# A change to a kernel

A Trainium2 kernel in Tile for eight cores. Each change is traced through the code before it is run; then its result is given, and at the end why.

## The inputs

From the reference program:

~~~python
D_MODEL = 1024
BATCH = 1
SEQ = 256
DEPTH = 1
HG_HEADS = 4
HG_DK = 128
HG_DV = 128
HG_KEY_WIDTH = HG_HEADS * HG_DK
HG_WIDTH = HG_HEADS * HG_DV
HG_CHUNK = 64
MB_HEADS = 8
MB_DH = 64
MB_WIDTH = MB_HEADS * MB_DH
MB_BLOCK = 256
MB_TOPK = 3
MB_QCHUNK = 16
REL_BUCKETS = 32
REL_MAX_DIST = 128
N_GROUPS = 4
EXPERTS_PER_GROUP = 8
N_EXPERTS = N_GROUPS * EXPERTS_PER_GROUP
TOP_K = 2
EXPERT_HIDDEN = 512
MOE_BLOCK = 128
DN_ALPHA = (2.0 * DEPTH) ** 0.25
DN_BETA = (8.0 * DEPTH) ** -0.25
NORM_EPS = 1e-5
IN_SIZES = (HG_KEY_WIDTH, HG_KEY_WIDTH, HG_WIDTH, HG_WIDTH, MB_WIDTH, MB_WIDTH, MB_WIDTH, D_MODEL, D_MODEL)
IN_COLS = sum(IN_SIZES)
kernel_name = 'hybrid_hgrn2_moba_hmoe_block'
_drawn_inputs = setup_float32
def setup_float32(seed: int = 0) -> dict:
    key = jax.random.key(0)
    ks = jax.random.split(key, 20)
    f32 = jnp.float32
    L = DEPTH
    def normal(k, shape, std):
        return jax.random.normal(k, shape, f32) * std
    col_scale = jnp.concatenate([jnp.full((n,), s, f32) for n, s in
                                 zip(IN_SIZES, (1.0, 1.0, DN_BETA, 1.0, 1.0, 1.0, DN_BETA, 1.0, 1.0))])
    return {
        'x': normal(ks[0], (BATCH, SEQ, D_MODEL), 1.0),
        'w_in': normal(ks[1], (L, D_MODEL, IN_COLS), D_MODEL ** -0.5) * col_scale,
        'b_in': normal(ks[2], (L, IN_COLS), 0.02),
        'lb_logits': normal(ks[3], (L + 1, HG_KEY_WIDTH), 0.5),
        'hg_norm_g': 1.0 + normal(ks[4], (L, HG_WIDTH), 0.1),
        'rel_bias': normal(ks[5], (REL_BUCKETS, MB_HEADS), 0.5),
        'w_proj_a': normal(ks[6], (L, HG_WIDTH, D_MODEL), DN_BETA * HG_WIDTH ** -0.5),
        'w_proj_b': normal(ks[7], (L, MB_WIDTH, D_MODEL), DN_BETA * MB_WIDTH ** -0.5),
        'w_out': normal(ks[8], (L, D_MODEL, D_MODEL), DN_BETA * D_MODEL ** -0.5),
        'ln1_g': 1.0 + normal(ks[9], (L, D_MODEL), 0.1),
        'ln1_b': normal(ks[10], (L, D_MODEL), 0.02),
        'w_group': normal(ks[11], (L, D_MODEL, N_GROUPS), D_MODEL ** -0.5),
        'b_group': normal(ks[12], (L, N_GROUPS), 0.01),
        'w_expert': normal(ks[13], (L, D_MODEL, N_EXPERTS), D_MODEL ** -0.5),
        'b_expert': normal(ks[14], (L, N_EXPERTS), 0.01),
        'w_gate_up': normal(ks[15], (L, N_EXPERTS, D_MODEL, 2 * EXPERT_HIDDEN), D_MODEL ** -0.5),
        'w_down': normal(ks[16], (L, N_EXPERTS, EXPERT_HIDDEN, D_MODEL), DN_BETA * EXPERT_HIDDEN ** -0.5),
        'ln2_g': 1.0 + normal(ks[17], (L, D_MODEL), 0.1),
        'ln2_b': normal(ks[18], (L, D_MODEL), 0.02),
    }
def setup_float32(seed=0):
    import zlib
    import numpy as np
    out = dict(_drawn_inputs(seed))
    spreads = {}
    factors = {'b_in': 4.448,
     'lb_logits': 6.653,
     'hg_norm_g': 3.82,
     'rel_bias': 4.593,
     'b_group': 15.424,
     'b_expert': 22.48,
     'ln2_b': 2.925}
    for name, (base, spread) in spreads.items():
        noise = np.random.default_rng([zlib.crc32(name.encode()), seed]).standard_normal(out[name].shape)
        drawn = base * np.exp(spread * noise) if base else spread * noise
        out[name] = __import__('jax').numpy.asarray(drawn.astype(out[name].dtype))
    for name, factor in factors.items():
        out[name] = (out[name] * factor).astype(out[name].dtype)
    return out
def setup_inputs():
    return {k: jnp.asarray(v).astype(jnp.bfloat16) for k, v in setup_float32(0).items()}
~~~

## The kernel

This version passes the check below.

~~~python
import contextlib
import math
import ml_dtypes
import numpy as np
import concourse.bass as bass
from concourse import mybir
BF = mybir.dt.bfloat16
F32 = mybir.dt.float32
ALU = mybir.AluOpType
ACTF = mybir.ActivationFunctionType
AX = mybir.AxisListType
ALPHA = 2.0 ** 0.25
EPS = 1e-5
LEVELS = (64, 32, 16, 8, 4, 2, 1)
CAP = 64
DEPTH = 4
N0, N1, N2, N3 = 6, 7, 4, 3
N4 = 48 - N0 - N1 - N2 - N3
GROUPS = [list(range(8))]
def input_shard_spec():
    A = ("core_a", "core_b", "hbm")
    return {
        "w_gate_up": (None, A, None, None),
        "w_down": (None, A, None, None),
        "w_out": (None, A, None),
        "w_proj_a": (None, None, A),
        "w_proj_b": (None, None, A),
    }
def _bucket(d):
    if d < 16:
        return d
    v = np.float32(np.log(np.float32(d) / np.float32(16))) / np.float32(math.log(128 / 16)) * np.float32(16)
    return min(16 + int(np.float32(v)), 31)
def _tables():
    cols, off = [], {}
    def put(name, arr):
        off[name] = sum(c.shape[1] for c in cols)
        cols.append(arr.reshape(128, -1).astype(np.float32))
    mk = np.zeros((32, 6, 32))
    for l, h in enumerate(LEVELS[2:]):
        for s in range(32):
            for t in range(32):
                if s // (2 * h) == t // (2 * h) and s % (2 * h) < h <= t % (2 * h):
                    mk[s, l, t] = 1
    mk[:, 5, :] = np.eye(32)
    put("mask", np.tile(mk.reshape(32, 192), (4, 1)))
    sel = np.zeros((128, 2, 2, 16))
    for r in range(128):
        for ql in range(2):
            sel[r, ql, ql, r % 16] = 1
    put("sel", sel)
    st = np.zeros((128, 128))
    for m in range(128):
        for n in range(128):
            if m // 64 == n // 64 and m % 16 == n % 16:
                st[m, n] = 1.0 / 1024
    put("seltok", st)
    oh = np.zeros((128, 384))
    for i in range(384):
        if i >= 128:
            oh[_bucket(i - 128), i] = 1
        else:
            oh[32, i] = -1e30
    put("oh", oh[:, ::-1])
    rw = np.zeros((128, 128))
    for m in range(128):
        rw[m // 16, m] = 1
    put("rows", rw)
    return np.concatenate(cols, 1).astype(ml_dtypes.bfloat16), off
def kernel(tc, ins, outs):
    nc = tc.nc
    out = outs[0]
    V, S, G, T, Q = nc.vector, nc.scalar, nc.gpsimd, nc.tensor, nc.sync
    tab, off = _tables()
    NT = tab.shape[1]
    tab_d = nc.inline_tensor(tab, name="k_tab")
    SYNC = mybir.DependencyInfo(mybir.DependencyClass.Sync, mybir.DependencyReason.DATA)
    def dep(a, b, why):
        tc.add_manual_dep(a.ins, b.ins.name, SYNC, reason=why)
    with (
        tc.tile_pool(name="w", bufs=1) as wp,
        tc.tile_pool(name="s", bufs=1) as sp,
        tc.tile_pool(name="ps", bufs=8, space=bass.MemoryType.PSUM) as pp,
        tc.tile_pool(name="dr", bufs=1, space=bass.MemoryType.DRAM) as dp,
    ):
        def sb(name, shape, dt=F32, tag=None):
            return sp.tile(shape, dt, name=name, tag=tag or name)
        def psf(name):
            return pp.tile([128, 512], F32, name=name, tag="ps")
        def psb(name):
            return pp.tile([128, 1024], BF, name=name, tag="ps")
        with contextlib.ExitStack() as ctx:
            hgA = sb("hgA", [128, 8, 128], BF)
            mbA = sb("mbA", [128, 4, 256], BF)
            p1r = sb("p1r", [128, 2, 1024], BF)
            x1n = sb("x1n", [128, 8, 256], BF)
            cA = sb("cA", [128, 2, 32])
            p2r = sb("p2r", [128, 2, 1024], BF)
            x2n = sb("x2n", [128, 8, 256], BF)
            recvs = [hgA, mbA, p1r, x1n, cA, p2r, x2n]
            ctx.enter_context(tc.manual_schedule())
            cc = ctx.enter_context(tc.collective(replica_groups=GROUPS, shared_outs=[r[:] for r in recvs], sems=10))
            se = cc.sems
            def xchg(k, dst, src, **kw):
                inc = cc.remote_dma_broadcast_einops(dst, src, remote_sem=se[k], **kw)
                cc.wait_inc(se[k], inc, acquire=[dst])
            S.preload_act_table_set("natural_log_exp_and_others")
            x = sb("x", [128, 2, 1024], BF)
            cst = sb("cst", [128, NT], BF)
            wi = wp.tile([128, 8, 960], BF, name="wi")
            bi = sb("bi", [1, 960], BF)
            ones = sb("ones", [128, 512], BF)
            xsrc = ins["x"][0].rearrange("(a p) d -> p a d", p=128)
            win = ins["w_in"][0]
            loads = []
            def paced(o, i, lag=3):
                c = Q.dma_start(out=o, in_=i)
                if len(loads) >= lag:
                    dep(c, loads[-lag], "keep the queues short")
                loads.append(c)
            def load_t(eng, name, w):
                eng.dma_start(out=cst[:, off[name] : off[name] + w], in_=tab_d[:, off[name] : off[name] + w])
            wgu = wp.tile([128, 4, 8, 1024], BF, name="wgu")
            rows = wgu[0:1, 3].rearrange("o k n -> o (k n)")
            lbr, ngr_, bir = rows[:, 0:1024], rows[:, 1024:1536], rows[:, 1536:7168]
            rbf = sb("rbf", [33, 8], BF)
            G.memset(rbf[:], 1.0)
            S.dma_start(out=x[:, 0], in_=xsrc[:, 0])
            Q.dma_start(out=lbr.rearrange("o (s n) -> o s n", s=2), in_=ins["lb_logits"][:, :].unsqueeze(0))
            S.dma_start(out=x[:, 1], in_=xsrc[:, 1])
            Q.dma_start(out=bir, in_=ins["b_in"][0:1, :])
            pq = nc.sync.partition_id()
            S.dma_start(out=rbf[0:32, :], in_=ins["rel_bias"][:, :])
            S.dma_start(out=cst[0:33, off["oh"] : off["oh"] + 512], in_=tab_d[0:33, off["oh"] : off["oh"] + 512])
            S.dma_start(out=ngr_, in_=ins["hg_norm_g"][0:1, :])
            tms = sb("tms", [128, 128])
            G.iota(tms[:], pattern=[[1, 128]], base=0, channel_multiplier=-1, allow_small_or_imprecise_dtypes=True)
            V.memset(ones[:], 1.0)
            ident = sb("ident", [128, 128], BF)
            V.tensor_scalar(ident[:], tms[:], 0.0, None, ALU.is_equal)
            ident = ident[:]
            mown = sb("mown", [128, 8, 128], BF)
            V.tensor_scalar(mown[:, 7], tms[:], 0.0, None, ALU.is_ge)
            for l, h in enumerate(LEVELS):
                c_ = mown[:, 7].rearrange("p (n w) -> p n w", w=2 * h)
                V.tensor_tensor(out=mown[:, l].rearrange("p (n w) -> p n w", w=2 * h), in0=c_, in1=c_[:, :, h - 1 : h].broadcast_to([128, 64 // h, 2 * h]), op=ALU.not_equal)
            pv = nc.vector.partition_id()
            hv = pv // 2
            mprev = sb("mprev", [128, 128], BF)
            ltri = sb("ltri", [128, 128], BF)
            V.tensor_scalar(mprev[:], tms[:], 0.0, None, ALU.is_lt)
            V.tensor_scalar(ltri[:], tms[:], 0.0, None, ALU.is_gt)
            head = pq // 2
            segs, pos = {}, 0
            for name, base, n in (
                ("i", 1024 + head * 128, 128), ("f", 512 + head * 128, 128), ("g", 1536 + head * 128, 128),
                ("q", head * 128, 128), ("v", 3072 + pq * 64, 64), ("mq", 2048 + pq * 64, 64),
                ("mk", 2560 + pq * 64, 64), ("ga", 3584 + pq * 128, 128), ("gb", 4608 + pq * 128, 128),
            ):
                segs[name] = (pos, n, base)
                pos += n
            boff = {"q": 0, "f": 128, "i": 256, "g": 384, "mq": 512, "mk": 576, "v": 640, "ga": 704, "gb": 832}
            def load_w(name):
                p0, n, base = segs[name]
                paced(wi[:, :, p0 : p0 + n], win[:, bass.ds(base, n)].rearrange("(k p) n -> p k n", p=128))
            load_w("f")
            load_w("q")
            Asb = sb("Asb", [128, 128], BF)
            G.memset(Asb[:], 0.0)
            nhalf = sb("nhalf", [128, 1])
            G.memset(nhalf[:], -0.5)
            epsr = sb("epsr", [128, 2])
            G.memset(epsr[:, 0:1], 0.0)
            G.memset(epsr[:, 1:2], EPS)
            par = sb("par", [128, 2])
            G.iota(par[:], pattern=[[1, 2]], base=0, channel_multiplier=0, allow_small_or_imprecise_dtypes=True)
            onef = sb("onef", [1, 128])
            G.memset(onef[:], 1.0)
            lnr = sb("lnr", [8, 4, 256], BF)
            for n, nm_ in enumerate(("ln1_g", "ln1_b", "ln2_g", "ln2_b")):
                ap0 = ins[nm_][0:1, :]
                G.dma_start(out=lnr[:, n, :], in_=bass.AP(ap0.tensor, ap0.offset, [[0, 2], [256, 4], [1, 256]]))
            wr = sb("wr", [128, 4, 2, 36], BF)
            wrg = sb("wrg", [128, 4, 2, 4], BF)
            wre = sb("wre", [128, 4, 2, 32], BF)
            G.dma_start(out=wrg[:].rearrange("p q h e -> p q (h e)"), in_=ins["w_group"][0].rearrange("(q p h) e -> p q (h e)", q=4, h=2))
            G.dma_start(out=wre[:].rearrange("p q h e -> p q (h e)"), in_=ins["w_expert"][0].rearrange("(q p h) e -> p q (h e)", q=4, h=2))
            br = sb("br", [1, 36], BF)
            G.dma_start(out=br[:, 0:4], in_=ins["b_group"][0:1, :])
            G.dma_start(out=br[:, 4:36], in_=ins["b_expert"][0:1, :])
            load_w("mq")
            load_w("mk")
            load_w("i")
            load_w("v")
            load_w("g")
            load_w("ga")
            load_w("gb")
            wpa = wp.tile([128, 4, 128], BF, name="wpa")
            wpb = wp.tile([128, 4, 128], BF, name="wpb")
            wo = wp.tile([128, 1024], BF, name="wo")
            paced(wpa[:], ins["w_proj_a"][0].rearrange("(h p) n -> p h n", p=128))
            paced(wpb[:], ins["w_proj_b"][0].rearrange("(p j) n -> p j n", j=4))
            paced(wo[:], ins["w_out"][0])
            wd = wp.tile([128, 4, 4, 1024], BF, name="wd")
            chunks, parts = [], []
            for e in range(4):
                gu = ins["w_gate_up"][0, e].rearrange("(k p) n -> p k n", p=128)
                dn = ins["w_down"][0, e].rearrange("(k p) n -> p k n", p=128)
                for c in range(8):
                    parts.append((wgu[:, e, c], gu[:, c]))
                for c in range(4):
                    if e < 3:
                        parts.append((wd[:, e, c], dn[:, c]))
                    else:
                        k, n_ = slice(c % 2 * 2, c % 2 * 2 + 2), slice(c // 2 * 512, c // 2 * 512 + 512)
                        parts.append((wd[:, e, k, n_], dn[:, k, n_]))
            def stream(n, after=None):
                for i in range(n):
                    o, s_ = parts[len(chunks)]
                    c = Q.dma_start(out=o, in_=s_)
                    if i == 0 and after is not None:
                        dep(c, after, "leave the queues to the exchange")
                    prev = (loads + chunks)[-DEPTH]
                    dep(c, prev, "pace the weight stream")
                    chunks.append(c)
            stream(N0)
            jf = sb("jf", [128, 1])
            def warm(n):
                pw = psf("pwm")
                for _ in range(n):
                    T.matmul(pw[:], lhsT=ones[:, 0:128], rhs=ones[:], start=True, stop=True)
            warm(4)
            xT = sb("xT", [128, 8, 256], BF)
            def x_t(a):
                for kh in range(2):
                    pt_ = psb("xtp")
                    for k in range(4):
                        kk_ = 4 * kh + k
                        T.transpose(pt_[:, k * 128 : (k + 1) * 128], x[:, a, kk_ * 128 : (kk_ + 1) * 128], ident)
                    eng = V.tensor_copy if kh == 0 else S.copy
                    eng(xT[:, 4 * kh : 4 * kh + 4, a * 128 : (a + 1) * 128], pt_[:, 0:512].rearrange("p (k t) -> p k t", k=4))
            x_t(0)
            lbd = sb("lbd1", [1, 2, 128])
            l0 = lbr[:, bass.ds(hv * 128, 128)]
            l1 = lbr[:, bass.ds(hv * 128 + 512, 128)]
            V.tensor_tensor(out=lbd[:, 0], in0=l1, in1=l0, op=ALU.subtract)
            V.tensor_tensor(out=lbd[:, 1], in0=l0, in1=l1, op=ALU.subtract)
            V.tensor_scalar(lbd[:], lbd[:], 40.0, None, ALU.min)
            rbt = sb("rbt", [33, 1], BF)
            V.tensor_copy(rbt[:], rbf[:, bass.ds(pv, 1)])
            x_t(1)
            xO = sb("xO", [128, 8, 128], BF)
            V.tensor_copy(xO[:], xT[:, :, bass.ds((pv % 2) * 128, 128)])
            for b0, r0, n_, w_, d_ in ((0, 0, 4, 128, hv * 128), (512, 2048, 3, 64, pv * 64), (704, 3584, 2, 128, pv * 128)):
                src_ = bir[:, r0 : r0 + n_ * (512 if r0 < 3584 else 1024)].rearrange("o (s n) -> o s n", s=n_)
                V.tensor_copy(bi[0:1, b0 : b0 + n_ * w_].rearrange("o (s n) -> o s n", s=n_), src_[:, :, bass.ds(d_, w_)])
            V.tensor_copy(jf[:], par[:, bass.ds(pv % 2, 1)])
            ngr = sb("ngr", [1, 128], BF)
            V.tensor_copy(ngr[:], ngr_[:, bass.ds(hv * 128, 128)])
            def proj_tok(o, lhs, name):
                p0, n, _ = segs[name]
                for k in range(8):
                    T.matmul(o, lhsT=lhs[:, k], rhs=wi[:, k, p0 : p0 + n], start=(k == 0), stop=False)
                T.matmul(o, lhsT=ones[0:1, 0:128], rhs=bi[0:1, boff[name] : boff[name] + n], start=False, stop=True)
            def proj_col(o, rhs, name, ntok):
                p0, n, _ = segs[name]
                for k in range(8):
                    T.matmul(o, lhsT=wi[:, k, p0 : p0 + n], rhs=rhs[:, k], start=(k == 0), stop=False)
                T.matmul(o, lhsT=bi[0:1, boff[name] : boff[name] + n], rhs=ones[0:1, 0:ntok], start=False, stop=True)
            x0 = xT[:, :, 0:128]
            x1_ = xT[:, :, 128:256]
            def b2(ap, n):
                return ap.unsqueeze(1).broadcast_to([ap.shape[0], n, ap.shape[1]])
            def fl(ap):
                return ap.rearrange("p a b -> p (a b)")
            BIGE = float(2.0**62)
            S.activation(lbd[:], lbd[:], ACTF.Exp)
            S.activation(lbd[:], lbd[:], ACTF.Ln, bias=1.0)
            S.activation(lbd[:], lbd[:], ACTF.Exp, scale=-1.0)
            warm(1)
            pf = psf("pf")
            proj_tok(pf[:, 128:256], x0, "f")
            proj_tok(pf[:, 0:128], xO, "f")
            ef = sb("ef", [128, 2, 128])
            S.activation(fl(ef[:]), pf[:, 0:256], ACTF.Exp, scale=-1.0)
            V.tensor_scalar(ef[:], ef[:], BIGE, None, ALU.min)
            plb = psf("plb")
            T.matmul(plb[:, 0:256], lhsT=onef[:], rhs=fl(lbd[:]), start=True, stop=True)
            lb_ = plb[:, 0:128]
            oml = sb("oml", [128, 128])
            S.copy(oml[:], plb[:, 128:256])
            ohp = psf("ohp")
            o_ = off["oh"]
            T.matmul(ohp[:, 0:384], lhsT=rbt[:].broadcast_to([33, 128]), rhs=cst[0:33, o_ : o_ + 384], start=True, stop=True)
            png = psf("png")
            T.matmul(png[:, 0:128], lhsT=ones[0:1, 0:128], rhs=ngr[:], start=True, stop=True)
            L1 = sb("L1", [128, 2, 128])
            L2 = sb("L2", [128, 2, 128])
            tl = sb("tl", [128, 2, 128])
            V.tensor_tensor(out=tl[:], in0=ef[:], in1=b2(lb_, 2), op=ALU.mult)
            S.activation(L1[:], ef[:], ACTF.Ln, bias=1.0)
            S.activation(L2[:], tl[:], ACTF.Ln, bias=1.0)
            wrow = sb("wrow", [128, 384], BF)
            V.tensor_copy(wrow[:], ohp[:, 0:384])
            load_t(G, "mask", 192 + 64 + 128)
            tb = sb("tb", [128, 256], BF)
            w0 = wrow[0:1, :]
            G.dma_start(out=tb[:], in_=bass.AP(w0.tensor, w0.offset + 127, [[384, 1], [-1, 128], [1, 256]]))
            pqt = psf("pqt")
            proj_col(pqt[:, 0:128], xO, "q", 128)
            lf = sb("lf", [128, 2, 128])
            lhi = sb("lhi", [128, 2, 128], BF)
            llo = sb("llo", [128, 2, 128], BF)
            V.tensor_tensor(out=lf[:], in0=L2[:], in1=L1[:], op=ALU.subtract)
            V.tensor_copy(lhi[:], lf[:])
            V.tensor_tensor(out=llo[:], in0=lf[:], in1=lhi[:], op=ALU.subtract)
            rf = sb("rf", [128, 2, 128])
            S.activation(rf[:], L1[:], ACTF.Exp, scale=-1.0)
            G.tensor_tensor(out=ef[:], in0=ef[:], in1=b2(oml[:], 2), op=ALU.mult)
            xs = sb("xs", [128, 256], BF)
            xr4 = ins["x"][0].rearrange("(a s p) (q f) -> s a q p f", a=2, s=8, q=4)
            pg_ = nc.gpsimd.partition_id()
            for a in range(2):
                G.dma_start(out=xs[64 * a : 64 * a + 64, :], in_=xr4[bass.ds(pg_, 1), a][0])
            seltok = sb("seltok", [128, 128])
            G.tensor_copy(seltok[:], cst[:, off["seltok"] : off["seltok"] + 128])
            G.tensor_copy(wr[:, :, :, 0:4], wrg[:])
            G.tensor_copy(wr[:, :, :, 4:36], wre[:])
            iota = sb("iota", [128, CAP])
            G.iota(iota[:], pattern=[[1, CAP]], base=-1000, channel_multiplier=0, allow_small_or_imprecise_dtypes=True)
            eq = sb("eq", [128, 128])
            S.activation(eq[:], pqt[:, 0:128], ACTF.Exp, scale=-1.0)
            V.tensor_scalar(eq[:], eq[:], BIGE, None, ALU.min)
            S.activation(eq[:], eq[:], ACTF.Ln, bias=1.0)
            S.activation(eq[:], eq[:], ACTF.Exp, scale=-1.0)
            kb = sb("kb", [128, 2, 128], BF)
            V.tensor_tensor(out=kb[:], in0=ef[:], in1=rf[:], op=ALU.mult)
            qT = sb("qT", [128, 128], BF)
            V.tensor_tensor(out=qT[:], in0=pqt[:, 0:128], in1=eq[:], op=ALU.mult)
            pm = psf("pm")
            proj_col(pm[0:64, 0:256], xT, "mq", 256)
            E = sb("E", [128, 9, 128], BF)
            QE = sb("QE", [128, 8, 128], BF)
            KE = sb("KE", [128, 7, 128], BF)
            for hlf in (1, 0):
                pe = psf("pe")
                for src, st in ((lhi, True), (llo, False)):
                    T.matmul(pe[:], lhsT=src[:, 0], rhs=fl(mown[:, 4 * hlf : 4 * hlf + 4]), start=st, stop=not st)
                S.activation(fl(E[:, 4 * hlf : 4 * hlf + 4]), pe[:], ACTF.Exp)
                if hlf:
                    pk = psb("pk")
                    for a in range(2):
                        T.transpose(pk[:, a * 128 : (a + 1) * 128], kb[:, a], ident)
                    kT = sb("kT", [128, 2, 128], BF)
                    V.tensor_copy(fl(kT[:]), pk[:, 0:256])
            pe = psf("pe")
            for src, st in ((lhi, True), (llo, False)):
                T.matmul(pe[:, 0:128], lhsT=src[:, 1], rhs=mprev[:], start=st, stop=not st)
            S.activation(E[:, 8], pe[:, 0:128], ACTF.Exp)
            proj_col(pm[0:64, 256:512], xT, "mk", 256)
            V.tensor_tensor(out=QE[:, 4:8], in0=E[:, 4:8], in1=b2(qT[:], 4), op=ALU.mult)
            V.tensor_tensor(out=KE[:, 4:7], in0=E[:, 4:7], in1=b2(kT[:, 0], 3), op=ALU.mult)
            V.tensor_tensor(out=QE[:, 0:4], in0=E[:, 0:4], in1=b2(qT[:], 4), op=ALU.mult)
            V.tensor_tensor(out=KE[:, 0:4], in0=E[:, 0:4], in1=b2(kT[:, 0], 4), op=ALU.mult)
            KP = sb("KP", [128, 128], BF)
            V.tensor_tensor(out=KP[:], in0=E[:, 8], in1=kT[:, 1], op=ALU.mult)
            mq = sb("mq", [64, 256], BF)
            mk = sb("mk", [64, 256], BF)
            S.mul(mq[:], pm[0:64, 0:256], 0.125)
            S.copy(mk[:], pm[0:64, 256:512])
            pS = psf("pS")
            for b in range(4):
                sl = slice(32 * b, 32 * b + 32)
                for l in range(6):
                    kl = KE[:, 2 + l, sl] if l < 5 else kT[:, 0, sl]
                    ql = QE[:, 2 + l, sl] if l < 5 else qT[:, sl]
                    T.matmul(pS[sl, l * 32 : l * 32 + 32], lhsT=kl, rhs=ql, start=True, stop=True, tile_position=(0, 32 * b))
            pA = psf("pA")
            T.matmul(pA[:, 0:128], lhsT=KP[:], rhs=QE[:, 7], start=True, stop=True)
            T.matmul(pA[0:64, 192:256], lhsT=KE[:, 0, 0:64], rhs=QE[:, 0, 64:128], start=True, stop=True)
            T.matmul(pA[0:32, 160:192], lhsT=KE[:, 1, 0:32], rhs=QE[:, 1, 32:64], start=True, stop=True)
            T.matmul(pA[64:96, 224:256], lhsT=KE[:, 1, 64:96], rhs=QE[:, 1, 96:128], start=True, stop=True)
            pz = psf("pz")
            T.matmul(pz[:, 0:128], lhsT=mq[:, 0:128], rhs=mk[:, 0:128], start=True, stop=False)
            T.matmul(pz[:, 0:128], lhsT=ident, rhs=tb[:, 128:256], start=False, stop=True)
            T.matmul(pz[:, 128:384], lhsT=mq[:, 128:256], rhs=mk[:], start=True, stop=False)
            T.matmul(pz[:, 128:384], lhsT=ident, rhs=tb[:], start=False, stop=True)
            pi = psf("pi")
            proj_tok(pi[:, 0:128], xO, "i")
            proj_tok(pi[:, 128:256], x0, "i")
            Sm = sb("Sm", [128, 6, 32])
            V.tensor_tensor(out=fl(Sm[:]), in0=pS[:, 0:192], in1=cst[:, off["mask"] : off["mask"] + 192], op=ALU.mult)
            AsT = sb("AsT", [128, 32], BF)
            with nc.allow_low_precision("one nonzero term per sum"):
                V.tensor_reduce(out=AsT[:], in_=Sm[:].rearrange("p a b -> p b a"), axis=AX.X, op=ALU.add)
            nm = sb("nm", [128, 2])
            V.tensor_reduce(out=nm[:, 0:1], in_=pz[:, 0:128], axis=AX.X, op=ALU.max, negate=True)
            V.tensor_reduce(out=nm[:, 1:2], in_=pz[:, 128:384], axis=AX.X, op=ALU.max, negate=True)
            APv = sb("APv", [128, 128], BF)
            S.mul(APv[:], pA[:, 0:128], jf[:])
            S.copy(Asb[0:64, 64:128], pA[0:64, 192:256])
            S.copy(Asb[0:32, 32:64], pA[0:32, 160:192])
            S.copy(Asb[64:96, 96:128], pA[64:96, 224:256])
            for b in range(4):
                sl = slice(32 * b, 32 * b + 32)
                S.copy(Asb[sl, sl], AsT[sl])
            pb = sb("pb", [128, 384], BF)
            rsum = sb("rsum", [128, 2])
            S.activation(pb[:, 0:128], pz[:, 0:128], ACTF.Exp, bias=nm[:, 0:1], accum_out=rsum[:, 0:1])
            S.activation(pb[:, 128:384], pz[:, 128:384], ACTF.Exp, bias=nm[:, 1:2], accum_out=rsum[:, 1:2])
            rr = sb("rr", [128, 2])
            V.reciprocal(rr[:], rsum[:])
            V.tensor_scalar(pb[:, 0:128], pb[:, 0:128], rr[:, 0:1], None, ALU.mult)
            V.tensor_scalar(pb[:, 128:384], pb[:, 128:384], rr[:, 1:2], None, ALU.mult)
            rs_ = sb("rs_", [128, 1])
            vi = sb("vi", [128, 2, 128], BF)
            S.copy(fl(vi[:]), pi[:, 0:256])
            pv_ = psf("pv")
            proj_tok(pv_[:, 0:64], x0, "v")
            proj_tok(pv_[:, 64:128], x1_, "v")
            pg = psf("pg")
            proj_tok(pg[:, 0:128], xO, "g")
            eg = sb("eg", [128, 128])
            S.activation(eg[:], pg[:, 0:128], ACTF.Exp, scale=-1.0)
            po = psf("po")
            T.matmul(po[:, 0:128], lhsT=APv[:], rhs=vi[:, 1], start=True, stop=False)
            T.matmul(po[:, 0:128], lhsT=Asb[:], rhs=vi[:, 0], start=False, stop=True)
            junk = sb("junk", [128, 128])
            ss = sb("ss", [128, 1])
            S.activation(junk[:], po[:, 0:128], ACTF.Square, accum_out=ss[:])
            V.tensor_scalar(eg[:], eg[:], BIGE, None, ALU.min)
            S.activation(eg[:], eg[:], ACTF.Ln, bias=1.0)
            S.activation(eg[:], eg[:], ACTF.Exp, scale=-1.0)
            V.tensor_scalar(ss[:], ss[:], 128 * EPS, None, ALU.add)
            G.tensor_tensor(out=rs_[:], in0=ss[:], in1=nhalf[:], op=ALU.pow)
            mv = sb("mv", [128, 2, 64], BF)
            V.tensor_copy(mv[:].rearrange("t a (j p) -> t a j p", j=4), pv_[:, 0:128].rearrange("t (a p j) -> t a j p", a=2, j=4))
            gg = sb("gg", [128, 128])
            V.tensor_tensor(out=gg[:], in0=pg[:, 0:128], in1=eg[:], op=ALU.mult)
            V.scalar_tensor_tensor(out=gg[:], in0=gg[:], scalar=128**0.5, in1=png[:, 0:128], op0=ALU.mult, op1=ALU.mult)
            on = sb("on", [128, 128], BF)
            V.scalar_tensor_tensor(out=on[:], in0=po[:, 0:128], scalar=rs_[:], in1=gg[:], op0=ALU.mult, op1=ALU.mult)
            def tanh_half(o, i):
                S.activation(o, i, ACTF.Tanh, scale=0.5)
            sg = []
            def gate(nmg):
                pgt = psf("pgt")
                proj_col(pgt[:, 0:256], xT, nmg, 256)
                t = sb("sg_" + nmg, [128, 256])
                tanh_half(t[:], pgt[:, 0:256])
                sg.append(t)
            gate("ga")
            ppt = psb("ppt")
            for c in range(3):
                T.transpose(ppt[:, c * 128 : (c + 1) * 128], pb[:, c * 128 : (c + 1) * 128], ident)
            pT = sb("pT", [128, 384], BF)
            V.tensor_copy(pT[:], ppt[:, 0:384])
            pmo = psf("pmo")
            T.matmul(pmo[0:64, 0:128], lhsT=mv[:, 0], rhs=pT[:, 0:128], start=True, stop=True)
            T.matmul(pmo[0:64, 128:256], lhsT=mv[:, 0], rhs=pT[:, 128:256], start=True, stop=False)
            T.matmul(pmo[0:64, 128:256], lhsT=mv[:, 1], rhs=pT[:, 256:384], start=False, stop=True)
            mo_ = sb("mo_", [64, 256], BF)
            mo_i = V.tensor_copy(mo_[:], pmo[0:64, 0:256])
            pot = psb("pot")
            T.transpose(pot[:, 0:128], on[:], ident)
            hg = sb("hg", [128, 128], BF)
            hg_i = V.tensor_copy(hg[:], pot[:, 0:128])
            gate("gb")
            p1 = sb("p1", [128, 2, 1024], BF, "p12")
            x1b = sb("x1b", [128, 256], BF)
            cw = sb("cw", [32, 32])
            x2b = sb("x2b", [128, 256], BF)
            lnp = sb("lnp", [128, 4, 256], BF)
            xa = sb("xa", [128, 256], F32, "tl")
            xah = sb("xah", [128, 256], BF)
            xal = sb("xal", [128, 256], BF)
            def layer_norm(n, src, hi, lo):
                ps, pst = psf("pl"), psf("pst")
                sq, sm_, mv_ = (sb("ln%d%s" % (n, c), [128, w]) for c, w in (("q", 1), ("s", 1), ("m", 4)))
                jk, jd = sb("ln%dj" % n, [128, 256], F32, "lnjk"), sb("ln%dd" % n, [128, 256], F32, "lnjd")
                v = ps[:, 0:256]
                T.matmul(v, lhsT=ident, rhs=hi, start=True, stop=False, skip_group_check=True)
                T.matmul(v, lhsT=ident, rhs=lo, start=False, stop=False, skip_group_check=True)
                for qh in range(2):
                    for a in range(2):
                        for ql in range(2):
                            c0 = (2 * qh + ql) * 256
                            b0 = 64 * a + 32 * qh
                            T.matmul(ps[b0 : b0 + 32, 0:256], lhsT=cst[:, off["sel"] + 32 * ql : off["sel"] + 32 * ql + 32],
                                     rhs=src[:, a, c0 : c0 + 256], start=False, stop=(ql == 1), tile_position=(0, b0), skip_group_check=True)
                S.activation(jk[:], v, ACTF.Square, accum_out=sq[:])
                V.tensor_scalar(jd[:], v, 1.0, 0.0, ALU.mult, ALU.add, accum_out=sm_[:])
                T.matmul(pst[:, 1:2], lhsT=seltok[:], rhs=sq[:], start=True, stop=True)
                T.matmul(pst[:, 0:1], lhsT=seltok[:], rhs=sm_[:], start=True, stop=True)
                V.tensor_tensor(out=mv_[:, 0:2], in0=pst[:, 0:2], in1=epsr[:], op=ALU.add)
                V.scalar_tensor_tensor(out=mv_[:, 2:3], in0=mv_[:, 0:1], scalar=mv_[:, 0:1], in1=mv_[:, 1:2], op0=ALU.mult, op1=ALU.subtract, reverse1=True)
                G.tensor_tensor(out=mv_[:, 3:4], in0=mv_[:, 2:3], in1=nhalf[:], op=ALU.pow)
                V.scalar_tensor_tensor(out=jd[:], in0=v, scalar=mv_[:, 0:1], in1=lnp[:, n], op0=ALU.subtract, op1=ALU.mult)
                return jd[:], mv_[:, 3:4]
            xchg(1, mbA[:], mo_[:], repeat="R (j p) f -> S (R p) j f", sizes={"p": 16})
            xchg(0, hgA[:], hg[:], repeat="R p f -> S p R f")
            G.tensor_scalar(xa[:], xs[:], ALPHA, None, ALU.mult)
            G.tensor_copy(xah[:], xa[:])
            G.tensor_tensor(out=xal[:], in0=xa[:], in1=xah[:], op=ALU.subtract)
            stream(N1, mo_i)
            pya = psf("pya")
            for h in range(4):
                T.matmul(pya[:, 0:256], lhsT=wpa[:, h], rhs=hgA[:, 2 * h : 2 * h + 2].rearrange("p a b -> p (a b)"), start=(h == 0), stop=(h == 3))
            pyb = psf("pyb")
            for h in range(4):
                T.matmul(pyb[:, 0:256], lhsT=wpb[:, h], rhs=mbA[:, h], start=(h == 0), stop=(h == 3))
            u1 = sb("u1", [128, 256], F32, "lf")
            u2 = sb("u2", [128, 256])
            ub = sb("ub", [128, 256], BF)
            for a in range(2):
                c = slice(128 * a, 128 * a + 128)
                V.scalar_tensor_tensor(out=u1[:, c], in0=sg[0][:, c], scalar=1.0, in1=pya[:, c], op0=ALU.add, op1=ALU.mult)
                V.scalar_tensor_tensor(out=u2[:, c], in0=sg[1][:, c], scalar=1.0, in1=pyb[:, c], op0=ALU.add, op1=ALU.mult)
                V.tensor_tensor(out=ub[:, c], in0=u1[:, c], in1=u2[:, c], op=ALU.add)
            for h in range(2):
                plr = psf("plr")
                T.matmul(plr[:], lhsT=cst[0:8, off["rows"] : off["rows"] + 128], rhs=lnr[:, 2 * h : 2 * h + 2].rearrange("p a b -> p (a b)"), start=True, stop=True)
                V.tensor_copy(lnp[:, 2 * h : 2 * h + 2].rearrange("p a b -> p (a b)"), plr[:])
            for hf in range(2):
                for a in range(2):
                    po2 = psf("po2")
                    T.matmul(po2[:], lhsT=ub[:, a * 128 : (a + 1) * 128], rhs=wo[:, hf * 512 : hf * 512 + 512], start=True, stop=True)
                    o_p1 = p1[:, a, hf * 512 : hf * 512 + 512]
                    if a == 0:
                        S.mul(o_p1, po2[:], 0.5)
                    else:
                        p1_i = V.tensor_scalar(o_p1, po2[:], 0.5, None, ALU.mult)
                h = slice(hf * 512, hf * 512 + 512)
                xchg((2, 3)[hf], p1r[:, :, h], p1[:, :, h], rearrange="R (S p) a f -> S (R p) a f")
            stream(N2, p1_i)
            t1, r1 = layer_norm(0, p1r, xah[:], xal[:])
            x1_i = V.scalar_tensor_tensor(out=x1b[:], in0=t1, scalar=r1, in1=lnp[:, 1], op0=ALU.mult, op1=ALU.add)
            xchg(4, x1n[:], x1b[:], repeat="R (b p) f -> S (R p) b f", sizes={"p": 16})
            stream(N3, x1_i)
            x1f = sb("x1f", [128, 256], F32, "ef")
            V.scalar_tensor_tensor(out=x1f[:], in0=t1, scalar=r1, in1=lnp[:, 1], op0=ALU.mult, op1=ALU.add)
            px = psb("px")
            for hf in range(2):
                T.transpose(px[:, hf * 128 : hf * 128 + 128], x1b[:].rearrange("p (t h) -> p h t", h=2)[:, hf], ident)
            xt1 = sb("xt1", [128, 4, 2, 2, 16], BF)
            S.copy(xt1[:], px[:, 0:256].rearrange("p (h a q t) -> p q h a t", h=2, a=2, q=4))
            plg = psf("plg")
            for q in range(4):
                for hf in range(2):
                    T.matmul(plg[0:32, 0:36], lhsT=xt1[:, q, hf].rearrange("p a t -> p (a t)"), rhs=wr[:, q, hf], start=(q == 0 and hf == 0), stop=False)
            T.matmul(plg[0:32, 0:36], lhsT=ones[0:1, 0:32], rhs=br[:], start=False, stop=True)
            lg = plg[0:32, 0:36]
            warm(8)
            rt = sb("rt", [32, 8])
            V.tensor_reduce(out=rt[:, 1:2], in_=lg[:, 0:4], axis=AX.X, op=ALU.max, negate=True)
            ge = sb("ge", [32, 4])
            S.activation(ge[:], lg[:, 0:4], ACTF.Exp, bias=rt[:, 1:2], accum_out=rt[:, 2:3])
            gm = sb("gm", [32, 4])
            V.tensor_scalar(gm[:], lg[:, 0:4], rt[:, 1:2], 0.0, ALU.add, ALU.is_lt)
            em = sb("em", [32, 4, 8])
            V.scalar_tensor_tensor(out=em[:], in0=gm[:].unsqueeze(2).broadcast_to([32, 4, 8]), scalar=-1e30, in1=lg[:, 4:36].rearrange("p (g e) -> p g e", g=4), op0=ALU.mult, op1=ALU.add)
            m8 = sb("m8", [32, 8])
            emf = em[:].rearrange("p g e -> p (g e)")
            V.max(out=m8[:], in_=emf)
            V.tensor_scalar(rt[:, 3:4], m8[:, 0:1], -1.0, None, ALU.mult)
            ee = sb("ee", [32, 32])
            S.activation(ee[:], emf, ACTF.Exp, bias=rt[:, 3:4])
            nu = sb("nu", [32, 32])
            V.scalar_tensor_tensor(out=nu[:], in0=emf, scalar=m8[:, 1:2], in1=ee[:], op0=ALU.is_ge, op1=ALU.mult, accum_out=rt[:, 4:5])
            V.tensor_tensor(out=rt[:, 5:6], in0=rt[:, 4:5], in1=rt[:, 2:3], op=ALU.mult)
            V.reciprocal(rt[:, 6:7], rt[:, 5:6])
            cw_i = V.tensor_scalar(cw[:], nu[:], rt[:, 6:7], None, ALU.mult)
            xchg(5, cA[:], cw[:], repeat="R (a p) e -> S (R p) a e", sizes={"p": 16})
            xc = sb("xc", [128, 256], F32, "rf")
            G.tensor_scalar(xc[:], x1f[:], ALPHA, None, ALU.mult)
            xch = sb("xch", [128, 256], BF)
            xcl = sb("xcl", [128, 256], BF)
            G.tensor_copy(xch[:], xc[:])
            G.tensor_tensor(out=xcl[:], in0=xc[:], in1=xch[:], op=ALU.subtract)
            stream(N4, cw_i)
            S.preload_act_table_set("silu_and_others")
            cm = sb("cm", [128, 2, 4])
            V.tensor_copy(cm[:], cA[:, :, bass.ds(pv * 4, 4)])
            slb = sb("slb", [128, 8], BF)
            cmf = cm[:].rearrange("p a e -> p (a e)")
            V.tensor_scalar(slb[:], cmf, 0.0, None, ALU.is_gt)
            pp_ = psf("pp_")
            lt = ltri[:]
            T.matmul(pp_[:, 0:4], lhsT=lt, rhs=slb[:, 0:4], start=True, stop=True)
            T.matmul(pp_[:, 4:8], lhsT=lt, rhs=slb[:, 4:8], start=True, stop=False)
            T.matmul(pp_[:, 4:8], lhsT=ones[:, 0:128], rhs=slb[:, 0:4], start=False, stop=True)
            pos_ = sb("pos_", [128, 8])
            V.scalar_tensor_tensor(out=pos_[:], in0=slb[:], scalar=-1000.0, in1=pp_[:, 0:8], op0=ALU.mult, op1=ALU.add)
            P = sb("P", [128, 8, CAP], BF)
            V.tensor_tensor(out=P[:], in0=iota[:].unsqueeze(1).broadcast_to([128, 8, CAP]), in1=pos_[:].unsqueeze(2).broadcast_to([128, 8, CAP]), op=ALU.is_equal)
            PW = sb("PW", [128, 8, CAP], BF, "E")
            G.tensor_tensor(out=PW[:], in0=P[:], in1=cmf.unsqueeze(2).broadcast_to([128, 8, CAP]), op=ALU.mult)
            xg = sb("xg", [128, 8, 4 * CAP], BF, "xT")
            x1v = x1n[:].rearrange("p b f -> p (b f)")
            for d2 in range(4):
                pgx = psf("pgx")
                for d in (2 * d2, 2 * d2 + 1):
                    for a in range(2):
                        T.matmul(pgx[:, (d % 2) * 256 : (d % 2) * 256 + 256], lhsT=x1v[:, a * 1024 + d * 128 : a * 1024 + d * 128 + 128],
                                 rhs=P[:, 4 * a : 4 * a + 4].rearrange("p e c -> p (e c)"), start=(a == 0), stop=(a == 1))
                eng = S.copy if d2 % 2 else V.tensor_copy
                eng(xg[:, 2 * d2 : 2 * d2 + 2].rearrange("p a b -> p (a b)"), pgx[:])
            ppw = psb("ppw")
            for sh in range(2):
                for a in range(2):
                    T.transpose(ppw[:, (2 * sh + a) * 128 : (2 * sh + a + 1) * 128], PW[:, 4 * a + 2 * sh : 4 * a + 2 * sh + 2].rearrange("p e c -> p (e c)"), ident)
            pwT = sb("pwT", [128, 4, 128], BF, "KE")
            V.tensor_copy(pwT[:].rearrange("p a b -> p (a b)"), ppw[:, 0:512])
            p2 = sb("p2", [128, 2, 1024], BF, "p12")
            ysb = sb("ysb", [128, 2, 1024], BF, "x")
            ht = sb("ht", [128, 4, 4, CAP], BF, "QE")
            def gate_up(e, fill=0):
                pgu = psf("pgu")
                for k in range(8):
                    for m in range(8):
                        T.matmul(pgu[:, m * 64 : m * 64 + 64], lhsT=wgu[:, e, k, m * 128 : m * 128 + 128], rhs=xg[:, k, e * 64 : e * 64 + 64], start=(k == 0 and m == 0), stop=(k == 7), skip_group_check=True)
                    if fill and k >= 4:
                        warm(fill)
                sl = sb("sl%d" % e, [128, 256], F32, ("lbd", "lbB", "L1", "L2")[e])
                S.activation(sl[:], pgu[:, 0:256], ACTF.Silu)
                V.tensor_tensor(out=ht[:, e].rearrange("p a b -> p (a b)"), in0=pgu[:, 256:512], in1=sl[:], op=ALU.mult)
            def down(py, e, hf):
                b0 = 64 * (e % 2)
                for kt in range(4):
                    T.matmul(py[b0 : b0 + 64, :], lhsT=ht[:, e, kt], rhs=wd[:, e, kt, hf * 512 : hf * 512 + 512], start=(kt == 0), stop=(kt == 3), tile_position=(0, b0))
            def ycopy(py, sh, hf):
                eng = S.copy if hf == 0 else V.tensor_copy
                eng(ysb[:, sh, hf * 512 : hf * 512 + 512], py[:])
            gate_up(0)
            gate_up(1)
            for hf in range(2):
                py = psf("py")
                down(py, 0, hf)
                down(py, 1, hf)
                ycopy(py, 0, hf)
            gate_up(2)
            pcs = [psf("pc") for _ in range(4)]
            for i in range(4):
                T.matmul(pcs[i][:], lhsT=pwT[:, i // 2], rhs=ysb[:, 0, i % 2 * 512 : i % 2 * 512 + 512], start=True, stop=False)
            pys = [psf("py") for _ in range(2)]
            for hf in range(2):
                down(pys[hf], 2, hf)
            gate_up(3, 1)
            warm(3)
            for hf in range(2):
                h = slice(hf * 512, hf * 512 + 512)
                down(pys[hf], 3, hf)
                S.copy(ysb[:, 1, hf * 512 : hf * 512 + 256], pys[hf][:, 0:256])
                V.tensor_copy(ysb[:, 1, hf * 512 + 256 : hf * 512 + 512], pys[hf][:, 256:512])
                for a in range(2):
                    T.matmul(pcs[2 * a + hf][:], lhsT=pwT[:, 2 + a], rhs=ysb[:, 1, h], start=False, stop=True)
                    eng = S.copy if a == 0 else V.tensor_copy
                    eng(p2[:, a, h], pcs[2 * a + hf][:])
                xchg((6, 7)[hf], p2r[:, :, h], p2[:, :, h], rearrange="R (S p) a f -> S (R p) a f")
            t2, r2 = layer_norm(2, p2r, xch[:], xcl[:])
            for a in range(2):
                h = slice(64 * a, 64 * a + 64)
                V.scalar_tensor_tensor(out=x2b[h], in0=t2[h], scalar=r2[h], in1=lnp[h, 3], op0=ALU.mult, op1=ALU.add)
                xchg((8, 9)[a], x2n[:, 4 * a : 4 * a + 4], x2b[h], repeat="R (b p) f -> S (R p) b f", sizes={"p": 16})
        for a in range(2):
            (Q, S)[a].dma_start(out=out[0, a * 128 : (a + 1) * 128, :], in_=x2n[:, 4 * a : 4 * a + 4].rearrange("p q f -> p (q f)"))
~~~

## The check

Each version is built for the chip and then run in the instruction-level simulator with its race detector on. The run must end, and the outputs must be finite and agree with the reference within bounds. A version can fail by a data race, a semaphore race, a deadlock, NaN or inf, wrong values, a read of memory that it has not written, or a refusal by the build. The simulator fills memory that was never written with NaN and refuses most reads of bytes that still belong to an earlier tile. Tile gives a tile its slot at its first write; tiles of one tag take their slots in the order in which the code first writes them, while other ready work may be reordered; a deadlock over slots is found when the kernel is built. The race detector takes semaphore waits and drains, with what follows from them, as order. Queue order serves between TensorE's matmuls and transposes, except in the row-tile case below; on another engine it does not order a compute instruction's write after an earlier compute instruction's read, whatever the distance. It also counts as data races, when nothing orders them, two engines on one PSUM bank and 32-partition quadrant, reads included; two matmuls from different row tiles of one tiling mode into one bank and quadrant; and two Pool instructions in which different Q7 cores both read or both write the same 16 partitions, the cores being counted from each operand's start partition. A wait on an engine's compute instruction covers its earlier compute instructions. Most reads of SBUF or PSUM bytes last written under another tensor's name are refused, padding included.

## Change 1, to the kernel above

~~~diff
--- before.py
+++ after.py
@@ -589,10 +589,15 @@
             T.matmul(pp_[:, 0:4], lhsT=lt, rhs=slb[:, 0:4], start=True, stop=True)
             T.matmul(pp_[:, 4:8], lhsT=lt, rhs=slb[:, 4:8], start=True, stop=False)
             T.matmul(pp_[:, 4:8], lhsT=ones[:, 0:128], rhs=slb[:, 0:4], start=False, stop=True)
+            pcn = psf("pcn")
+            for a in range(2):
+                T.matmul(pcn[:, 0:4], lhsT=ones[:, 0:128], rhs=slb[:, 4 * a : 4 * a + 4], start=(a == 0), stop=(a == 1))
             pos_ = sb("pos_", [128, 8])
             V.scalar_tensor_tensor(out=pos_[:], in0=slb[:], scalar=-1000.0, in1=pp_[:, 0:8], op0=ALU.mult, op1=ALU.add)
             P = sb("P", [128, 8, CAP], BF)
             V.tensor_tensor(out=P[:], in0=iota[:].unsqueeze(1).broadcast_to([128, 8, CAP]), in1=pos_[:].unsqueeze(2).broadcast_to([128, 8, CAP]), op=ALU.is_equal)
+            most = sb("most", [128, 1], mybir.dt.int32)
+            V.tensor_reduce(out=most[:], in_=pcn[:, 0:4], axis=AX.X, op=ALU.max)
             PW = sb("PW", [128, 8, CAP], BF, "E")
             G.tensor_tensor(out=PW[:], in0=P[:], in1=cmf.unsqueeze(2).broadcast_to([128, 8, CAP]), op=ALU.mult)
             xg = sb("xg", [128, 8, 4 * CAP], BF, "xT")
@@ -614,23 +619,52 @@
             p2 = sb("p2", [128, 2, 1024], BF, "p12")
             ysb = sb("ysb", [128, 2, 1024], BF, "x")
             ht = sb("ht", [128, 4, 4, CAP], BF, "QE")
-            def gate_up(e, fill=0):
-                pgu = psf("pgu")
+            def gate_up(e, fill=0, xg_=xg, ht_=ht, pgu=None):
+                pgu = psf("pgu") if pgu is None else pgu
                 for k in range(8):
                     for m in range(8):
-                        T.matmul(pgu[:, m * 64 : m * 64 + 64], lhsT=wgu[:, e, k, m * 128 : m * 128 + 128], rhs=xg[:, k, e * 64 : e * 64 + 64], start=(k == 0 and m == 0), stop=(k == 7), skip_group_check=True)
+                        T.matmul(pgu[:, m * 64 : m * 64 + 64], lhsT=wgu[:, e, k, m * 128 : m * 128 + 128], rhs=xg_[:, k, e * 64 : e * 64 + 64], start=(k == 0 and m == 0), stop=(k == 7), skip_group_check=True)
                     if fill and k >= 4:
                         warm(fill)
                 sl = sb("sl%d" % e, [128, 256], F32, ("lbd", "lbB", "L1", "L2")[e])
                 S.activation(sl[:], pgu[:, 0:256], ACTF.Silu)
-                V.tensor_tensor(out=ht[:, e].rearrange("p a b -> p (a b)"), in0=pgu[:, 256:512], in1=sl[:], op=ALU.mult)
-            def down(py, e, hf):
+                V.tensor_tensor(out=ht_[:, e].rearrange("p a b -> p (a b)"), in0=pgu[:, 256:512], in1=sl[:], op=ALU.mult)
+            def down(py, e, hf, ht_=ht):
                 b0 = 64 * (e % 2)
                 for kt in range(4):
-                    T.matmul(py[b0 : b0 + 64, :], lhsT=ht[:, e, kt], rhs=wd[:, e, kt, hf * 512 : hf * 512 + 512], start=(kt == 0), stop=(kt == 3), tile_position=(0, b0))
+                    T.matmul(py[b0 : b0 + 64, :], lhsT=ht_[:, e, kt], rhs=wd[:, e, kt, hf * 512 : hf * 512 + 512], start=(kt == 0), stop=(kt == 3), tile_position=(0, b0))
             def ycopy(py, sh, hf):
                 eng = S.copy if hf == 0 else V.tensor_copy
                 eng(ysb[:, sh, hf * 512 : hf * 512 + 512], py[:])
+            def more(rnd, fa, fb):
+                pos2 = sb("pos2", [128, 8])
+                V.tensor_scalar(pos2[:], pos_[:], -float(CAP * rnd), None, ALU.add)
+                P2 = sb("P2", [128, 8, CAP], BF)
+                V.tensor_tensor(out=P2[:], in0=iota[:].unsqueeze(1).broadcast_to([128, 8, CAP]), in1=pos2[:].unsqueeze(2).broadcast_to([128, 8, CAP]), op=ALU.is_equal)
+                PW2 = sb("PW2", [128, 8, CAP], BF)
+                V.tensor_tensor(out=PW2[:], in0=P2[:], in1=cmf.unsqueeze(2).broadcast_to([128, 8, CAP]), op=ALU.mult)
+                wi2 = wp.tile([128, 8, 960], BF, name="wi2", tag="wi")
+                xg2, ysb2 = wi2[:, :, 0:256], wi2[:, :, 256:512].rearrange("p (s k) n -> p s k n", s=2)
+                for d in range(8):
+                    for a in range(2):
+                        T.matmul(fa[:, 0:256], lhsT=x1v[:, a * 1024 + d * 128 : a * 1024 + d * 128 + 128],
+                                 rhs=P2[:, 4 * a : 4 * a + 4].rearrange("p e c -> p (e c)"), start=(a == 0), stop=(a == 1))
+                    V.tensor_copy(xg2[:, d], fa[:, 0:256])
+                for sh in range(2):
+                    for a in range(2):
+                        T.transpose(fb[:, (2 * sh + a) * 128 : (2 * sh + a + 1) * 128], PW2[:, 4 * a + 2 * sh : 4 * a + 2 * sh + 2].rearrange("p e c -> p (e c)"), ident)
+                pwT2 = sb("pwT2", [128, 4, 128], BF)
+                V.tensor_copy(pwT2[:].rearrange("p a b -> p (a b)"), fb[:, 0:512])
+                ht2 = sb("ht2", [128, 4, 4, CAP], BF)
+                for e in range(4):
+                    gate_up(e, xg_=xg2, ht_=ht2, pgu=fa)
+                for sh in range(2):
+                    for hf in range(2):
+                        down(fa, 2 * sh, hf, ht2)
+                        down(fa, 2 * sh + 1, hf, ht2)
+                        V.tensor_copy(ysb2[:, sh, 2 * hf : 2 * hf + 2], fa[:].rearrange("p (k n) -> p k n", k=2))
+                    for i in range(4):
+                        T.matmul(pcs[i][:], lhsT=pwT2[:, 2 * sh + i // 2], rhs=ysb2[:, sh, i % 2 * 2 : i % 2 * 2 + 2], start=False, stop=False)
             gate_up(0)
             gate_up(1)
             for hf in range(2):
@@ -645,6 +679,11 @@
             pys = [psf("py") for _ in range(2)]
             for hf in range(2):
                 down(pys[hf], 2, hf)
+            n_most = nc.values_load(most[0:1, 0:1], engines=[mybir.EngineType.PE, mybir.EngineType.Activation, mybir.EngineType.DVE], min_val=0, max_val=256)
+            with tc.If(n_most > CAP):
+                fa, fb = psf("fa"), psb("fb")
+                for rnd in range(1, 256 // CAP):
+                    more(rnd, fa, fb)
             gate_up(3, 1)
             warm(3)
             for hf in range(2):
~~~

### Trace

1. The hunks, in order.
   - Hunk 1a adds `pcn`, a PSUM tile of tag "ps", written by two matmuls of `ones` by `slb[:, 4a:4a+4]`.
   - Hunk 1b adds `most`, [128,1] int32, a VectorE max over `pcn[:, 0:4]`.
   - Hunk 2a parameterises `gate_up` (`xg_`, `ht_`, `pgu`) and `down` (`ht_`).
   - Hunk 2b adds `more`: SBUF tiles `pos2`, `P2`, `PW2`, `pwT2`, `ht2`, and `wi2` on tag "wi". It uses PSUM `fa` and `fb` and accumulates into `pcs`.
   - Hunk 3 loads `most[0:1, 0:1]` into registers on three engines. Under `tc.If(n_most > CAP)` it writes `fa` and `fb` and calls `more` for rnd 1, 2, 3.

2. `pcn`: does it hold the count per expert? `slb` is [128, 8] with column 4a+e. At a=0 start is True and at a=1 stop is True, so every row of `pcn[:, e]` is the sum of 256 flags. All 128 output partitions are written, so the zero region covers all four quadrants of one bank. The flags are 0 or 1, so the fp32 sum is exact. VectorE takes one PSUM input here and writes SBUF, which is legal. At this point `pp_` and `pcn` occupy two of eight banks, so space for the bank is not a question.

3. `most`: does the int32 output meet a refusal? The kernel wraps only the bf16 *add* reduction in `allow_low_precision`. This one is a max, where nothing accumulates, into a 4-byte type. Counts of at most 256 convert exactly, well under 2^24. Whether the guard inspects dtype alone is not shown, so a small residue stays.

4. The parameterised functions: do the old calls change? With the defaults, `xg_` is `xg`, `ht_` is `ht`, and `pgu` is a new `psf("pgu")`. Both tiles exist before the definitions that bind them. Old calls are identical. `down(pys[hf], 2, hf)` still takes `ht` by default.

5. Slots of "ps". By the `If` the first writes have given slots to four `pcs` tiles and two `pys` tiles, all live until the tail.
   - `gate_up(2)`'s `pgu` is finished once its Silu and multiply have read it.
   - `fa` and `fb` make 4+2+2 = 8, exactly `bufs=8`.
   - Inside `more`, every `gate_up` passes `pgu=fa` and `fill` is 0, so neither `psf` nor `warm` asks for a ninth slot.
   - After the `If`, `gate_up(3, 1)` takes `pgu` and one `pwm` at a time in the two freed slots: again 8.
   - Neither slot depends on a later release of `pcs` or `pys`. No cycle.

6. SBUF space. The bytes per partition are close to the limit and are summed.
   - Pool "w": 15360 + 65536 + 1024 + 1024 + 2048 + 32768 = 117760.
   - Pool "s", receive tiles: 20736.
   - `x` through `ltri`: 12176.
   - `Asb` through `jf`: 4064.
   - `xT`, `lbd1`, `rbt`, `xO`, `ngr`: 7426.
   - `ef` through `eq`: 10752.
   - `kb` through `on`: 13152.
   - `sg_ga` through the layer-norm tiles: 14000.
   - `u2` through `P`, with tags "lbd" and "lbB": 6704.
   - The "s" sum is 89010, so the old total is 206770, plus about 494 for rounding small tiles to 32 bytes: 207264.
   - New: `pos2` 32, `P2` 1024, `PW2` 1024, `pwT2` 1024, `ht2` 2048, `most` 32 = 5184. The total is 212448.
   - The Trainium skill's SBUF page gives 224 − 16, about 208 KiB usable, which is about 212,800. About 400 bytes remain. `wi2` adds nothing because it takes the "wi" slot at the same [128, 8, 960] size. It fits, though tightly, if no hidden allocation exceeds that.

7. `wi2`: are `wi`'s readers done? The last reads of `wi` are in `gate("gb")`, far before. `wi2` takes the slot at its first write, `V.tensor_copy(xg2[:, d], fa[:, 0:256])`. Columns 0:256 are written for all eight d before `gate_up` reads them under the name `wi2`. `ysb2` is columns 256:512, viewed as [128, 2, 4, 256]. For each sh, both hf write k = 0..1 and 2..3 before the four matmuls read k = 0..1 or 2..3. Columns 512:960 are never read. In rounds 2 and 3 new tiles of the same tags wait for the preceding round's accessors, all in the same block.

8. Values of a round. `pos_` is −1000 plus the rank for a chosen token, and the bare rank otherwise. For rnd=1 the subtraction of 64 makes ranks 64..127 match `iota` −1000..−937. For rnd=3, ranks 192..255 match. An unchosen token is at least 0 − 192 = −192, which matches nothing. Three extra rounds cover 256 tokens.

9. PSUM accumulation in `more`. Does `start=True` on `fa` harm `pcs`? They are different tiles, hence different banks. `gate_up` on `fa` raises start once, at k=0, m=0, clearing the bank over all quadrants. `down` for even e writes partitions 0:64 and for odd e 64:128, in disjoint quadrants, each starting at kt=0. The contraction is the full 128 rows, so they are not different row tiles. The PSUM page says a matmul without `first_mm` adds where the bit is set. `pcs` was started over all 512 columns before the block, and the rounds use start=False, so they add. The last matmul after the block also adds.

10. Shapes. `pcs[i][:]` is [128, 512]; rhs `ysb2[:, sh, i%2*2 : i%2*2+2]` is [128, 2, 256], 512 elements with later steps inside the partition's own row (960 elements apart within 7680). The SBUF page's rule that partitions come from dim 0 alone holds. Other matmuls here pass a flattened rhs, so whether the builder compares shape or element count is not printed. `pwT2[:, 2*sh + i//2]` matches the transposes' order 2·sh + a.

11. Engines of the block. `more` issues on TensorE, VectorE and ScalarE only: `PW2` is on `V`, whereas the original `PW` is on `G`. That is exactly the engine list of `values_load`. No DMA or exchange is inside, so cores that differ in the branch cannot leave one another waiting.

12. Both branches. The register load follows `most` through a tracked tile. If the branch is skipped, nothing afterwards reads `wi2`, `ht2`, `fa` or `pwT2`; `pcs` already holds sh=0; `sl3` is rewritten before its read. If it is taken, `wgu[:, 3]` and `wd[:, 3]` are read earlier than before, but the streamed DMAs were all issued by `stream(N4, cw_i)` and depend on nothing in the block. How semaphore counts balance on the skipped path is Tile's work and is not printed.

13. Weighing. No printed line shows a fault. The riskiest new access is `fa`/`fb` taking the last two banks beside `pcs` and `pys`; `gate_up(e, xg_=xg2, ht_=ht2, pgu=fa)` closes it by asking for no further bank. Second is SBUF with roughly 400 bytes to spare. Residual doubt lies in builder checks on the 3-D rhs, the int32 reduction, and an `If` inside a manual schedule. The forecast is that the version passes.

Verdict before the run: it passes the check (chance of passing: 66 in 100).

### Result

The version passed the check.

## Why change 1 passed

A near version deadlocked:

~~~text
concourse.bass_interp.DeadlockException: Deadlock detected!
Tile pgx_1045 (needed by I-1037, BassTileConditionalBlock from kernel.py::686) is waiting for a slot of tag 'ps' of pool 'ps' (bufs=8); only 6 of that tag's slots are held (by pc_1007, pc_1008, pc_1009, pc_1010, py_1015, py_1016), but this control-flow block can't start until as many are free as its body uses.
If the tiles on a line above must be live at the same time, raise bufs= for their tag or give some of them another tag.
Core 0, ins I-2140, InstMatmult from kernel.py::626 deadlocked waiting for instruction I-1037, BassTileConditionalBlock from kernel.py::686 to start in instruction I-2140
[cut]
~~~

From that version to this one:

~~~diff
--- before.py
+++ after.py
@@ -620,6 +620,6 @@
             ysb = sb("ysb", [128, 2, 1024], BF, "x")
             ht = sb("ht", [128, 4, 4, CAP], BF, "QE")
-            def gate_up(e, fill=0, xg_=xg, ht_=ht):
-                pgu = psf("pgu")
+            def gate_up(e, fill=0, xg_=xg, ht_=ht, pgu=None):
+                pgu = psf("pgu") if pgu is None else pgu
                 for k in range(8):
                     for m in range(8):
@@ -637,5 +637,5 @@
                 eng = S.copy if hf == 0 else V.tensor_copy
                 eng(ysb[:, sh, hf * 512 : hf * 512 + 512], py[:])
-            def more(rnd):
+            def more(rnd, fa, fb):
                 pos2 = sb("pos2", [128, 8])
                 V.tensor_scalar(pos2[:], pos_[:], -float(CAP * rnd), None, ALU.add)
@@ -647,24 +647,21 @@
                 xg2, ysb2 = wi2[:, :, 0:256], wi2[:, :, 256:512].rearrange("p (s k) n -> p s k n", s=2)
                 for d in range(8):
-                    pgx = psf("pgx")
                     for a in range(2):
-                        T.matmul(pgx[:, 0:256], lhsT=x1v[:, a * 1024 + d * 128 : a * 1024 + d * 128 + 128],
+                        T.matmul(fa[:, 0:256], lhsT=x1v[:, a * 1024 + d * 128 : a * 1024 + d * 128 + 128],
                                  rhs=P2[:, 4 * a : 4 * a + 4].rearrange("p e c -> p (e c)"), start=(a == 0), stop=(a == 1))
-                    V.tensor_copy(xg2[:, d], pgx[:, 0:256])
-                ppw = psb("ppw")
+                    V.tensor_copy(xg2[:, d], fa[:, 0:256])
                 for sh in range(2):
                     for a in range(2):
-                        T.transpose(ppw[:, (2 * sh + a) * 128 : (2 * sh + a + 1) * 128], PW2[:, 4 * a + 2 * sh : 4 * a + 2 * sh + 2].rearrange("p e c -> p (e c)"), ident)
+                        T.transpose(fb[:, (2 * sh + a) * 128 : (2 * sh + a + 1) * 128], PW2[:, 4 * a + 2 * sh : 4 * a + 2 * sh + 2].rearrange("p e c -> p (e c)"), ident)
                 pwT2 = sb("pwT2", [128, 4, 128], BF)
-                V.tensor_copy(pwT2[:].rearrange("p a b -> p (a b)"), ppw[:, 0:512])
+                V.tensor_copy(pwT2[:].rearrange("p a b -> p (a b)"), fb[:, 0:512])
                 ht2 = sb("ht2", [128, 4, 4, CAP], BF)
                 for e in range(4):
-                    gate_up(e, xg_=xg2, ht_=ht2)
+                    gate_up(e, xg_=xg2, ht_=ht2, pgu=fa)
                 for sh in range(2):
                     for hf in range(2):
-                        py = psf("py")
-                        down(py, 2 * sh, hf, ht2)
-                        down(py, 2 * sh + 1, hf, ht2)
-                        V.tensor_copy(ysb2[:, sh, 2 * hf : 2 * hf + 2], py[:].rearrange("p (k n) -> p k n", k=2))
+                        down(fa, 2 * sh, hf, ht2)
+                        down(fa, 2 * sh + 1, hf, ht2)
+                        V.tensor_copy(ysb2[:, sh, 2 * hf : 2 * hf + 2], fa[:].rearrange("p (k n) -> p k n", k=2))
                     for i in range(4):
                         T.matmul(pcs[i][:], lhsT=pwT2[:, 2 * sh + i // 2], rhs=ysb2[:, sh, i % 2 * 2 : i % 2 * 2 + 2], start=False, stop=False)
@@ -685,6 +682,7 @@
             n_most = nc.values_load(most[0:1, 0:1], engines=[mybir.EngineType.PE, mybir.EngineType.Activation, mybir.EngineType.DVE], min_val=0, max_val=256)
             with tc.If(n_most > CAP):
+                fa, fb = psf("fa"), psb("fb")
                 for rnd in range(1, 256 // CAP):
-                    more(rnd)
+                    more(rnd, fa, fb)
             gate_up(3, 1)
             warm(3)
~~~

The place most likely to break was bank supply around the `If`. Before it, `pcs` and the two `py` tiles hold six of eight "ps" slots, and all six stay live because their last matmuls come after the block. The body may therefore use only two further banks in total. `fa, fb = psf("fa"), psb("fb")` takes exactly two for all three rounds, and `gate_up(e, xg_=xg2, ht_=ht2, pgu=fa)` keeps `pgu = psf("pgu") if pgu is None else pgu` from asking for a third. `down(fa, 2 * sh, hf, ht2)` also reuses `fa`.

The near version created a `pgx` per d, a `ppw`, a `pgu` per expert and a `py` per half inside the body. Its message states the rule: six slots are held by four `pc` and two `py` tiles, and "this control-flow block can't start until as many are free as its body uses". That body could not recycle its way through two slots; the block waited for banks whose owners finish only after it.

The accumulation holds too: `start=False, stop=False` adds onto banks that `pcs` had already started, and `fa` and `fb` are other banks.

On a chip. No chip run of this version is shown, and a pass in the simulator leaves that open.

The trace in hindsight. The forecast was right. Step 5 decided it: six held plus `fa` and `fb` is eight, with no further request in the body. It reasoned from simultaneous tiles; the message adds that the block needs its slots free before it starts.

Step 12 is right that, with the branch taken, "`wgu[:, 3]` and `wd[:, 3]` are read earlier than before": the block adds an earlier reader of both, while `gate_up(3, 1)` and the last `down` calls still follow it.

The result settles the doubts of steps 3, 10 and 13: the int32 max, the three-dimensional rhs and the `If` were accepted. Step 6's fit also held, though its exact margin is not shown by the run. Step 12 left semaphore balance to unprinted Tile behaviour. Whether the run took the branch is not printed.

To carry over. When a conditional block is added while PSUM tiles stay live across it, count the slots held at its start plus all the further slots its body uses against `bufs`; allocating scratch banks once and reusing them through every round keeps that count small.
